# A change to a kernel

A Trainium2 kernel in Tile for eight cores. Each change is traced through the code before it is run; then its result is given, and at the end why.

## The inputs

From the reference program:

~~~python
D_MODEL = 1024
BATCH = 1
SEQ = 512
DEPTH = 1
DEC_BATCH = 1
DEC_SEQ = 512
PAST_LEN = 128
RET_HEADS = 4
RET_DK = 128
RET_DV = 256
RET_CHUNK = 128
ATT_GROUPS = ((128, 1), (512, 4), (2048, 16))
ATT_HEADS_PER_GROUP = 8
ATT_HEADS = ATT_HEADS_PER_GROUP * len(ATT_GROUPS)
ATT_DH = 64
N_EXPERTS = 16
EC_CAPACITY_FACTOR = 2
EXPERT_HIDDEN = 2048
ROPE_THETA = 10000.0
EPS = 1e-6
N_BRANCHES = 2
RQ = RET_HEADS * RET_DK
RV = RET_HEADS * RET_DV
AQ = ATT_HEADS * ATT_DH
A_OUT = ATT_HEADS_PER_GROUP * ATT_DH
IN_COLS = 2 * RQ + 2 * RV + 3 * AQ + N_BRANCHES * D_MODEL
kernel_name = "hybrid_retention_dilated_attn_ec_moe_encoder"
_drawn_inputs = setup_float32
def setup_float32(seed: int = 0) -> dict:
    key = jax.random.key(0)
    ks = jax.random.split(key, 20)
    f32 = jnp.float32
    def nrm(k, shape, scale):
        return jax.random.normal(k, shape, f32) * scale
    base_decay = jnp.log(1.0 - 2.0 ** (-5.0 - jnp.arange(RET_HEADS, dtype=f32)))
    return {
        "x_prompt": nrm(ks[0], (BATCH, SEQ, D_MODEL), 1.0),
        "x_sample": nrm(ks[1], (DEC_BATCH, DEC_SEQ, D_MODEL), 1.0),
        "norm_mix": 1.0 + nrm(ks[2], (DEPTH, D_MODEL), 0.02),
        "w_in": nrm(ks[3], (DEPTH, D_MODEL, IN_COLS), D_MODEL ** -0.5),
        "ret_log_decay_fwd": base_decay[None] * jnp.exp(nrm(ks[4], (DEPTH, RET_HEADS), 0.1)),
        "ret_log_decay_bwd": base_decay[None] * jnp.exp(nrm(ks[5], (DEPTH, RET_HEADS), 0.1)),
        "ret_norm": 1.0 + nrm(ks[6], (DEPTH, RV), 0.02),
        "w_ret_out": nrm(ks[7], (DEPTH, RV, D_MODEL), RV ** -0.5),
        "w_att_out": nrm(ks[8], (DEPTH, A_OUT, D_MODEL), A_OUT ** -0.5),
        "w_out": nrm(ks[9], (DEPTH, D_MODEL, D_MODEL), D_MODEL ** -0.5),
        "norm_ffn": 1.0 + nrm(ks[10], (DEPTH, D_MODEL), 0.02),
        "w_router": nrm(ks[11], (DEPTH, D_MODEL, N_EXPERTS), D_MODEL ** -0.5),
        "w_exp_gate": nrm(ks[12], (DEPTH, N_EXPERTS, D_MODEL, EXPERT_HIDDEN), D_MODEL ** -0.5),
        "w_exp_up": nrm(ks[13], (DEPTH, N_EXPERTS, D_MODEL, EXPERT_HIDDEN), D_MODEL ** -0.5),
        "w_exp_down": nrm(ks[14], (DEPTH, N_EXPERTS, EXPERT_HIDDEN, D_MODEL), EXPERT_HIDDEN ** -0.5),
        "norm_final": 1.0 + nrm(ks[15], (D_MODEL,), 0.02),
    }
def setup_float32(seed=0):
    import zlib
    import numpy as np
    out = dict(_drawn_inputs(seed))
    spreads = {}
    factors = {'norm_mix': 3.18, 'ret_norm': 4.974, 'norm_ffn': 3.349, 'norm_final': 2.857}
    for name, (base, spread) in spreads.items():
        noise = np.random.default_rng([zlib.crc32(name.encode()), seed]).standard_normal(out[name].shape)
        drawn = base * np.exp(spread * noise) if base else spread * noise
        out[name] = __import__('jax').numpy.asarray(drawn.astype(out[name].dtype))
    for name, factor in factors.items():
        out[name] = (out[name] * factor).astype(out[name].dtype)
    return out
def setup_inputs():
    return {k: jnp.asarray(v).astype(jnp.bfloat16) for k, v in setup_float32(0).items()}
~~~

## The kernel

This version passes the check below. Parts that the changes do not touch are left out, as marked.

~~~python
import math
import numpy as np
import concourse.bass as bass
from concourse import mybir
from concourse.libnrt import PhysicalAddress, get_dma_mask_from_physical, logical_to_physical_core_id
E8 = ("core_a", "core_b", "hbm")
BF = mybir.dt.bfloat16
F16 = mybir.dt.float16
F32 = mybir.dt.float32
I32 = mybir.dt.int32
ACT = mybir.ActivationFunctionType
ALU = mybir.AluOpType
AX = mybir.AxisListType
GROUPS = [list(range(8))]
EPS = 1e-6
def input_shard_spec():
    return {
        "w_exp_gate": (None, E8, None, None),
        "w_exp_up": (None, E8, None, None),
        "w_exp_down": (None, E8, None, None),
    }
def _tables():
# ... lines 23 to 44 left out
    m0 = np.abs(np.arange(256)[None, :] - 64 - p[:, None]) <= 64
    c["mask01"] = np.where(np.concatenate([m0, m1, m2, m0[:, :192]], 1), 0, -1e30).astype(bf)
    wneg = np.zeros((128, 128), np.float32)
    wneg[[0, 1, 64, 65]] = -1
    c["wneg"] = wneg.astype(bf)
    f = np.zeros((128, 64 + 64 + 128 + 16), np.float32)
    f[:, 256:264] = ((64 * (8 - np.arange(8)) - 1) / 64)[None, :]
    f[:, 264:272] = 255.5 / 64
    f[:, 0:64] = np.arange(64)[None, :]
    f[:, 64:128] = (p[:, None] % 64) == np.arange(64)[None, :]
    f[:, 128:256] = (p[:, None] // 64) == (pp[None, :] // 64)
    c["f32c"] = f
# ... lines 57 to 59 left out
def kernel(tc, ins, outs, dbg=None):
    nc = tc.nc
    pid = nc.partition_id()
# ... lines 63 to 69 left out
    with es, tc.manual_schedule(engines={mybir.EngineType.SP}):
        const = es.enter_context(tc.tile_pool(name="const", bufs=1))
        psum = es.enter_context(tc.tile_pool(name="psum", bufs=1, space=bass.MemoryType.PSUM))
        keep = es.enter_context(tc.tile_pool(name="keep", bufs=1))
        w1p = es.enter_context(tc.tile_pool(name="w1p", bufs=1))
        def mm_tile(name, shape=(128, 512), dt=F32):
            return psum.tile(list(shape), dt, name=name, tag="mm", bufs=6)
        def acc_tile(name):
            return psum.tile([128, 512], F32, name=name, tag="acc", bufs=2)
        T = {}
        def load_tab(pool, k, eng):
            a = tabs[k]
            T[k] = pool.tile(list(a.shape), dts[k], name="t_" + k)
            src = a.ap() if hasattr(a, "ap") and callable(a.ap) else a[:]
            eng.dma_start(out=T[k][:], in_=a[:])
        mhalf = const.tile([128, 1], F32, name="mhalf")
        nc.gpsimd.memset(mhalf[:], -0.5)
        hb = const.tile([128, 2, 32], BF, name="hb")
# ... lines 88 to 90 left out
        def rsqrt(t, eps):
            d = nc.gpsimd.tensor_scalar(out=t[:], in0=t[:], scalar1=eps, scalar2=None, op0=ALU.add)
            if pows:
                after(d, pows[-1])
            pows.append(nc.gpsimd.tensor_tensor(out=t[:], in0=t[:], in1=mhalf[:], op=ALU.pow))
        def after(inst, prev):
            tc.add_manual_dep(inst.ins, prev.ins.name, mybir.DependencyInfo(mybir.DependencyClass.NoSync, mybir.DependencyReason.SCHED_ONLY), reason="order of one engine's work")
        wz = const.tile([128, 512], BF, name="wz")
        nc.vector.memset(wz[:], 0.0)
        def warm_pe(n, prev=None):
            ps = mm_tile("ps_warm")
            for k in range(n):
                m = nc.tensor.matmul(ps[:], lhsT=wz[:, 0:128], rhs=wz[:], start=True, stop=True)
                if prev is not None:
                    after(m, prev)
        trig = {}
        def exchange(name, out, in_, **kw):
            with tc.collective(replica_groups=GROUPS, shared_outs=[out], sems=1, stream=name) as cc:
                inc = cc.remote_dma_broadcast_einops(out, in_, remote_sem=cc.sems[0], **kw)
                trig[name] = cc.last_trigger
                cc.wait_inc(cc.sems[0], inc, acquire=[out])
        x1 = keep.tile([128, 1024], F32, name="x1")
        gain_f = keep.tile([128, 1024], BF, name="gain_f")
        prob = keep.tile([128, 16], F32, name="prob")
        left = es.enter_context(contextlib.ExitStack())
        ring = left.enter_context(tc.tile_pool(name="ring", bufs=5))
        p2 = left.enter_context(tc.tile_pool(name="p2", bufs=1))
        right = es.enter_context(contextlib.ExitStack())
        mixp = right.enter_context(tc.tile_pool(name="mix", bufs=1, side="right", reuse_waits="tile"))
        att = left.enter_context(contextlib.ExitStack())
        attp = att.enter_context(tc.tile_pool(name="att", bufs=1))
        xin = [attp.tile([128, 2, 1024], BF, name=f"xin{i}") for i in range(4)]
        warm = const.tile([128, 1], F32, name="warm")
        nc.scalar.activation(out=warm[:], in_=mhalf[:], func=ACT.Exp)
        rows = mixp.tile([128, 1024], BF, name="rows")
# ... lines 126 to 128 left out
        ones = mixp.tile([128, 128], BF, name="ones")
        nc.gpsimd.memset(ones[:], 1.0)
        def load_x(i):
            for w, nm in enumerate(("x_prompt", "x_sample")):
                nc.sync.dma_start(out=xin[i][:, w, :], in_=ins[nm][0, i * 128:(i + 1) * 128, :], cond=(s_id == w))
        for i in range(3):
            load_x(i)
        gains = p2.tile([128, 2, 8], F32, name="gains")
        def gain_cols(n):
            ps = mm_tile("ps_gc", (128, 8))
            for k in range(8):
                nc.tensor.matmul(ps[:, k:k + 1], lhsT=rows[32 * n:32 * n + 1, k * 128:(k + 1) * 128], rhs=ones[32 * n:32 * n + 1, 0:1], start=True, stop=True)
            nc.vector.tensor_copy(out=gains[:, n, :], in_=ps[:])
        def gain_rows(n, dst):
            for h in range(2):
                ps = mm_tile("ps_gr")
                nc.tensor.matmul(ps[:], lhsT=ones[32 * n:32 * n + 1, :], rhs=rows[32 * n:32 * n + 1, h * 512:h * 512 + 512], start=True, stop=True)
                nc.scalar.activation(out=dst[:, h * 512:h * 512 + 512], in_=ps[:], func=ACT.Copy)
# ... lines 147 to 149 left out
        def unit(name):
            return ring.tile([128, 8, 512], BF, name=name, tag="wr", bufs=5)
        def wload(t, offs, w, js=None):
            for j, off in enumerate(offs):
                if js is None or j in js:
                    nc.sync.dma_start(out=t[:, :, j * w:j * w + w], in_=w_in[:, bass.ds(off, w)].rearrange("(k p) c -> p k c", p=128))
        def dload(t, src, n=512, gate=None):
            ds = []
            o = t[:] if n == 512 else t[:].rearrange("p k c -> p (k c)").rearrange("p (k c) -> p k c", c=n)
            kk = o.shape[1] // 2
            sv = src.rearrange("(k p) c -> p k c", p=128)
            for j in range(2):
                ds.append(nc.sync.dma_start(out=o[:, j * kk:j * kk + kk, :], in_=sv[:, j * kk:j * kk + kk, :]))
            if gate is not None:
                gated_by(ds[0], gate)
            return o
# ... lines 166 to 172 left out
        dist = mixp.tile([128, 896], F16, name="dist")
        iota_i = nc.gpsimd.iota(dist[:], pattern=[[1, 896]], base=-384, channel_multiplier=-1, allow_small_or_imprecise_dtypes=True)
        lg = mixp.tile([128, 2], BF, name="lg")
# ... lines 176 to 180 left out
        xown = p2.tile([128, 1024], BF, name="xown")
        nc.sync.dma_start(out=xown[0:64, :], in_=ins["x_prompt"][0, bass.ds(pid * 64, 64), :])
        nc.sync.dma_start(out=xown[64:128, :], in_=ins["x_sample"][0, bass.ds(pid * 64, 64), :])
        gret = mixp.tile([128, 2], BF, name="gret")
# ... lines 185 to 192 left out
        def wquarter(t, src, q):
            sv = src[:, q * 512:(q + 1) * 512].rearrange("(k p) c -> p k c", p=128)
            return [nc.sync.dma_start(out=t[:, 4 * j:4 * j + 4, q * 512:(q + 1) * 512], in_=sv[:, 4 * j:4 * j + 4, :]) for j in range(2)]
        def wdown(t, src, qs=range(8)):
            return [nc.sync.dma_start(out=t[:, 2 * q:2 * q + 2, :], in_=src[q * 256:(q + 1) * 256, :].rearrange("(k p) c -> p k c", p=128)) for q in qs]
        def gated_by(dma, name):
            mark = const.tile([1, 1], F32, name="mark_" + name)
            m = nc.gpsimd.memset(mark[:], 0.0)
            after(m, trig[name])
            tc.add_manual_dep(dma.ins, m.ins.name, mybir.DependencyInfo(mybir.DependencyClass.Sync, mybir.DependencyReason.DATA), reason="load queues behind the exchange")
        wgA = w1p.tile([128, 8, 2048], BF, name="wgA", tag="w1")
        for q in range(2):
            wquarter(wgA, ins["w_exp_gate"][0, 0], q)
        w_r = p2.tile([128, 8, 16], BF, name="w_r")
        nc.sync.dma_start(out=w_r[:], in_=ins["w_router"][0].rearrange("(k p) c -> p k c", p=128), allow_slow_non_contiguous=True)
        gain_2 = p2.tile([128, 1024], BF, name="gain_2")
# ... lines 209 to 215 left out
        hT = attp.tile([128, 8, 512], F16, name="hT")
        def row_scale(src):
            junk = p2.tile([128, 1024], BF, name="junk", tag="x1gg")
            ss = mixp.tile([128, 1], F32, name="ss", bufs=2)
            nc.scalar.activation(out=junk[:], in_=src, func=ACT.Square, scale=1.0 / 32, accum_out=ss[:])
            rsqrt(ss, EPS)
            return ss
        def norm_a(src):
            ss = row_scale(src)
            xn = mixp.tile([128, 1024], F16, name="xn", bufs=3)
            d = nc.vector.tensor_scalar(out=xn[:], in0=src, scalar1=ss[:], scalar2=None, op0=ALU.mult)
            return xn, d
        def norm_b(xn, dst):
            ps = mm_tile("pst", (128, 8, 128), F16)
            for k in range(8):
                nc.tensor.transpose(ps[:, k, :], xn[:, k * 128:(k + 1) * 128], T["id16"][:])
            return nc.vector.tensor_tensor(out=dst, in0=ps[:], in1=gmix.unsqueeze(2).to_broadcast([128, 8, 128]), op=ALU.mult)
        def xa(i):
            return norm_a(xin[i][:, bass.ds(s_id, 1), :].rearrange("p a d -> p (a d)"))
        def xb(i, xn):
            return norm_b(xn, hT[:, :, i * 128:(i + 1) * 128])
        rots = {}
        def rot_a(w, scale, name):
            ps = mm_tile("ps_" + name)
            for k in range(8):
                nc.tensor.matmul(ps[:], lhsT=w[:, k, :], rhs=hT[:, k, :], start=(k == 0), stop=(k == 7))
            xs = mixp.tile([128, 512], F16, name="rot_x", bufs=3)
            nc.scalar.activation(out=xs[:], in_=ps[:], func=ACT.Copy, scale=scale)
            rots[name] = xs
        def rot_b(tab, pi, name):
            xs = rots[name]
            t1 = mixp.tile([128, 512], F16, name="rot_a", bufs=2)
            nc.vector.tensor_tensor(out=t1[:], in0=xs[:], in1=T[tab][:, 0, :], op=ALU.mult)
            t2 = mixp.tile([128, 512], F16, name="rot_b", bufs=2)
# ... lines 250 to 257 left out
            o = (attp if name[0] == "a" else mixp).tile([128, 512], F16, name=name)
# ... lines 259 to 262 left out
        def qa(g):
            rot_a(aw[g][0][:, :, aw[g][1]:aw[g][1] + 128], 0.125, f"aq{g}")
        def ka(g):
            rot_a(aw[g][0][:, :, aw[g][1] + 128:aw[g][1] + 256], 1.0, f"ak{g}")
        def qb(g):
            qT[g] = rot_b("trig_a", 1, f"aq{g}")
        def kb(g):
            kT[g] = rot_b("trig_a", 1, f"ak{g}")
        rv = mixp.tile([128, 4, 256], F16, name="rv")
        gg = mixp.tile([128, 4, 256], F16, name="gg")
# ... lines 273 to 281 left out
        for i in range(4):
# ... lines 283 to 288 left out
            th = mixp.tile([128, 256], F32, name="th", bufs=2)
            nc.scalar.activation(out=th[:], in_=ps[:, 256:512], func=ACT.Tanh, scale=0.5)
            nc.vector.scalar_tensor_tensor(out=gg[:, i, :], in0=th[:], scalar=1.0, in1=ps[:, 256:512], op0=ALU.add, op1=ALU.mult)
        T["maskmax"] = attp.tile([128, 4, 512], BF, name="maskmax")
        after(nc.gpsimd.memset(T["maskmax"][:], 0.0), pows[-1])
        for sg in (1, -1):
# ... lines 295 to 297 left out
        dz = mixp.tile([128, 896], F32, name="dz", tag="dz")
        dec = mixp.tile([128, 896], F16, name="dec")
        nlg = mixp.tile([128, 2], F32, name="nlg")
        after(nc.vector.tensor_copy(out=nlg[:, 0:1], in_=lg[:, 0:1]), hT3)
        dn_ = mixp.tile([128, 896], F32, name="dneg", tag="sd")
        after(nc.vector.tensor_scalar(out=nlg[:, 1:2], in0=lg[:, 1:2], scalar1=-1.0, scalar2=None, op0=ALU.mult), hT3)
# ... lines 304 to 312 left out
        sd = mixp.tile([128, 4, 512], F16, name="sd", tag="sd")
# ... lines 314 to 319 left out
        gated = mixp.tile([128, 4, 256], F16, name="gated")
        for i in range(4):
# ... lines 322 to 324 left out
            junk = mixp.tile([128, 256], BF, name="junk2", bufs=2)
            ss = mixp.tile([128, 1], F32, name="ssr", bufs=2)
# ... lines 327 to 330 left out
        pre = p2.tile([128, 4], F32, name="pre")
# ... lines 332 to 337 left out
        rsend = mixp.tile([128, 2, 512], F16, name="rsend")
# ... lines 339 to 343 left out
        rrecv = p2.tile([128, 2, 8, 64], F16, name="rrecv")
# ... lines 345 to 347 left out
        w_rg = p2.tile([128, 8, 16], F16, name="w_rg")
# ... lines 349 to 352 left out
        gsend = p2.tile([128, 4, 512], F16, name="gsend", tag="gx")
        grecv = p2.tile([128, 4, 8, 64], F16, name="grecv")
        pend = {}
        def gate_half(c, j):
            gate_k(c, range(4 * j, 4 * j + 4))
        def gate_k(c, ks):
            if ks[0] == 0:
                pend[c] = acc_tile("ps_g") if c < 3 else mm_tile("ps_g3")
            ps = pend[c]
            for k in ks:
                nc.tensor.matmul(ps[:], lhsT=ug[:, k, c * 128:(c + 1) * 128], rhs=hT[:, k, :], start=(k == 0), stop=(k == 7))
            if ks[-1] == 7:
                d = nc.scalar.activation(out=gsend[:, c, :], in_=ps[:], func=ACT.Tanh, scale=0.5)
                if c == 3:
                    after(d, recx)
        def send_gates(name, cs):
            exchange(name, grecv[:, cs], gsend[:, cs, :].rearrange("p c (s t) -> p c s t", s=8), rearrange="R p c S t -> S p c R t")
        def v_half(i, j):
            if j == 0:
                pend["v", i] = acc_tile("ps_v")
            ps = pend["v", i]
            o, lt = (ps[:, 0:128], slice(i * 128, (i + 1) * 128)) if j == 0 else (ps[:, 128:384], slice(i, None, 4))
            rhs = slice(0, 128) if j == 0 else slice(128, 384)
            for k in range(8):
                nc.tensor.matmul(o, lhsT=hT[:, k, lt], rhs=uC[:, k, rhs], start=(k == 0), stop=(k == 7))
            if j == 1:
                for sl in range(2):
                    c = 64 * sl
                    nc.scalar.activation(out=va[i][:, :, sl, c:c + 64], in_=ps[:, 0:384].rearrange("p (g c) -> p g c", g=3)[:, :, c:c + 64], func=ACT.Copy)
# ... lines 382 to 387 left out
        w2p = es.enter_context(tc.tile_pool(name="w2p", bufs=1, side="right", reuse_waits="tile"))
        wuA = w2p.tile([128, 8, 2048], BF, name="wuA", tag="w2")
        w3a = es.enter_context(tc.tile_pool(name="w3a", bufs=1, side="right", reuse_waits="tile"))
        t_o1 = w3a.tile([128, 16, 512], BF, name="uo1", tag="big")[:, 0:8, :]
# ... lines 392 to 395 left out
        big = [attp.tile([128, 2048], F16, name=f"ptva{i}", tag=f"xin{i}") for i in range(4)]
# ... lines 397 to 399 left out
        mcol = attp.tile([128, 4, 2, 2], F32, name="mcol")
        fill = [(v_half, 0, 0), (v_half, 0, 1), (gate_half, 1, 0), (gate_half, 1, 1), (v_half, 1, 0), (v_half, 1, 1), (v_half, 2, 0), (v_half, 2, 1)]
        for a in range(4):
            for sl in range(2):
# ... lines 404 to 408 left out
                for h in range(2):
                    n = 512 if h == 0 else 256
                    junk = attp.tile([128, 512], BF, name="junk3", bufs=2)
# ... lines 412 to 415 left out
        min_ = attp.tile([128, 4, 128], BF, name="min_")
        after(nc.gpsimd.memset(min_[:], 0.0), pows[3])
        mf = attp.tile([128, 4, 2], F32, name="mf")
# ... lines 419 to 425 left out
        def pv(i, sl):
            lo, hi = max(0, 128 * i - 64), min(512, 128 * i + 192)
            for g in (1, 2, 0):
                if g == 0:
                    o, rr = po[sl][:, lo:hi], pts[i, sl][:, gofs[i][0]:gofs[i][0] + hi - lo]
                else:
                    o, rr = po[sl][:, i::4], pts[i, sl][:, gofs[i][g]:gofs[i][g] + 128]
                nc.tensor.matmul(o, lhsT=va[i][:, g, sl, :], rhs=rr, start=(i == 0 and g == 1), stop=(i == 3 and g == 0), skip_group_check=True)
        scs = {}
        def geom(i):
            lo, hi = max(0, 128 * i - 64), min(512, 128 * i + 192)
            n0 = hi - lo
            o12, o0, mo = (256, 0, 0) if i < 3 else (0, 256, 256)
            if i == 0:
                o12, mo = 192, 64
            gofs[i] = (o0, o12, o12 + 128)
            return lo, hi, n0, o0, mo
        def scores_qk(i):
            lo, hi, n0, o0, mo = geom(i)
            scs[i] = sc = [mm_tile(f"sc{sl}") for sl in range(2)]
            for sl in range(2):
                r = slice(64 * sl, 64 * sl + 64)
                for g in (1, 2):
                    o = slice(gofs[i][g], gofs[i][g] + 128)
                    nc.tensor.matmul(sc[sl][:, o], lhsT=kT[g][r, i::4], rhs=qT[g][r, i::4], start=(g == 1), stop=False, skip_group_check=True)
                o = slice(o0, o0 + n0)
                nc.tensor.matmul(sc[sl][:, o], lhsT=kT[0][r, 128 * i:128 * i + 128], rhs=qT[0][r, lo:hi], start=False, stop=False, skip_group_check=True)
        def scores(i):
# ... lines 454 to 464 left out
            for sl in range(2):
                pt = big[i][:, 512 * sl:512 * sl + 512]
                n = 256 + n0
                sx = attp.tile([128, 512], F32, name="sx", bufs=2)
# ... lines 469 to 474 left out
        mrow = attp.tile([128, 512], BF, name="mrow")
# ... lines 476 to 491 left out
        asend = attp.tile([128, 512], F16, name="asend")
        dn = attp.tile([128, 512], F32, name="dn")
        rec, RC = dn, 288
        after(nc.scalar.activation(out=warm[:], in_=mhalf[:], func=ACT.Ln, scale=-2.0), lastexp)
# ... lines 496 to 501 left out
        for cs in (slice(0, RC), slice(RC, 512)):
            for sl in range(2):
                num = slice(64 * sl, 64 * sl + 64)
                last = nc.vector.tensor_tensor(out=asend[num, cs], in0=po[sl][num, cs], in1=rec[num, cs], op=ALU.mult)
        arecv = p2.tile([128, 8, 64], F16, name="arecv")
        exchange("att", arecv[:], asend[:].rearrange("p (s t) -> p s t", s=8), rearrange="R p S t -> S p R t")
        att.close()
        w3p = es.enter_context(tc.tile_pool(name="w3p", bufs=1, side="right", reuse_waits="tile"))
        h2a = w3a.tile([128, 8, 1024], F16, name="h2a", tag="big")
        wdA = w3p.tile([128, 16, 1024], BF, name="wdA", tag="w3")
        for q in range(2, 4):
            d = wquarter(wuA, ins["w_exp_up"][0, 0], q)
            if q == 2:
                gated_by(d[0], "att")
        wdown(wdA, ins["w_exp_down"][0, 0], range(2))
        mt = p2.tile([128, 8, 128], F16, name="mt")
# ... lines 518 to 520 left out
        tc.add_manual_dep(trig["gateB"].ins, trig["att"].ins.name, mybir.DependencyInfo(mybir.DependencyClass.NoSync, mybir.DependencyReason.SCHED_ONLY), reason="the attention first")
        def branch(name, h, nk, lhs, rhs, g):
            ps = mm_tile(name, (128, 4, 128))
            for j in range(4):
                for k in range(nk):
                    nc.tensor.matmul(ps[:, j, :], lhsT=lhs(k, slice(j * 128, (j + 1) * 128)), rhs=rhs(k), start=(k == 0), stop=(k == nk - 1))
            u = p2.tile([128, 4, 128], F16, name=f"u{name}{h}")
            d = nc.vector.scalar_tensor_tensor(out=u[:], in0=grecv[:, :, 2 * g:2 * g + 2, :].rearrange("p c s t -> p c (s t)"), scalar=1.0, in1=ps[:], op0=ALU.add, op1=ALU.mult)
            after(d, last)
            return u
# ... lines 531 to 534 left out
        ssx = p2.tile([128, 3], F32, name="ssx")
        x1g = p2.tile([128, 1024], F16, name="x1g")
        h2T = p2.tile([128, 8, 128], F16, name="h2T")
        psr = acc_tile("ps_r")
        PO = ((0, 512), (512, 256), (768, 256))
# ... lines 540 to 544 left out
        xs = p2.tile([128, 1024], F32, name="xs", tag="gx")
        after(nc.vector.tensor_scalar(out=xs[:], in0=xown[:], scalar1=pre[:, 0:1], scalar2=None, op0=ALU.mult), last)
        for n, (c0, w) in enumerate(PO):
            hs = slice(c0, c0 + w)
            nc.vector.scalar_tensor_tensor(out=x1g[:, hs], in0=pso[n][:], scalar=pre[:, 3:4], in1=xs[:, hs], op0=ALU.mult, op1=ALU.add)
            junk = p2.tile([128, 512], BF, name="junk4")
# ... lines 551 to 558 left out
        rs = p2.tile([128, 2], F32, name="rs2")
# ... lines 560 to 562 left out
        nm = p2.tile([128, 1], F32, name="nm")
        nc.vector.tensor_reduce(out=nm[:], in_=psr[:, 0:16], axis=AX.X, op=ALU.max, negate=True)
        lt = p2.tile([128, 16], F32, name="lt")
        lt_i = nc.vector.tensor_scalar(out=lt[:], in0=psr[:, 0:16], scalar1=nm[:], scalar2=None, op0=ALU.add)
        x1gg = p2.tile([128, 1024], F16, name="x1gg", tag="x1gg")
        after(nc.vector.tensor_tensor(out=x1gg[:], in0=x1g[:], in1=gain_2[:], op=ALU.mult), lt_i)
        sm = p2.tile([128, 1], F32, name="sm")
        nc.scalar.activation(out=prob[:], in_=lt[:], func=ACT.Exp, scale=rs[:, 0:1], accum_out=sm[:])
        nc.vector.reciprocal(out=sm[:], in_=sm[:])
        d = nc.vector.tensor_scalar(out=prob[:], in0=prob[:], scalar1=sm[:], scalar2=1e-30, op0=ALU.mult, op1=ALU.max)
        for n, (c0, w) in enumerate(PO):
            hs = slice(c0, c0 + w)
            after(nc.vector.scalar_tensor_tensor(out=x1[:, hs], in0=pso[n][:], scalar=0.5, in1=xown[:, hs], op0=ALU.mult, op1=ALU.add), d)
        h2 = p2.tile([128, 1024], F16, name="h2")
        nc.scalar.activation(out=h2[:], in_=x1gg[:], func=ACT.Copy, scale=rs[:, 0:1])
        ac = keep.tile([128, 8, 2], F32, name="ac")
        exchange("aff", ac[:], prob[:].rearrange("p (s e) -> p s e", s=8), rearrange="R p S e -> S p R e")
        exchange("h2", h2a[:], h2[:], repeat="R p f -> S p R f")
        tc.add_manual_dep(trig["h2"].ins, trig["aff"].ins.name, mybir.DependencyInfo(mybir.DependencyClass.NoSync, mybir.DependencyReason.SCHED_ONLY), reason="the small exchange first")
        prs = []
        for e in range(2):
            prs.append(mm_tile(f"pr{e}", (128, 8, 32)))
            after(nc.tensor.matmul(prs[e][:], lhsT=T["f32c"][:, 128:256], rhs=T["f32c"][:, 256 + 8 * e:264 + 8 * e].unsqueeze(2).to_broadcast([128, 8, 32]), start=True, stop=False, skip_group_check=True), lastr)
        warm_pe(10, lastr)
        gated_by(wdown(wdA, ins["w_exp_down"][0, 0], range(2, 8))[0], "h2")
# ... lines 588 to 590 left out
        rp = es.enter_context(tc.tile_pool(name="rank", bufs=1, reuse_waits="tile"))
        key = rp.tile([128, 8, 2], F32, name="key")
# ... lines 593 to 595 left out
        rank = rp.tile([128, 8, 2], F32, name="rank")
        iota64, id2, bones = T["f32c"][:, 0:64], T["f32c"][:, 64:128], T["f32c"][:, 128:256]
        S = rp.tile([128, 8, 2, 64], F16, name="S", tag="S")
        def onehot(e):
            nc.vector.tensor_tensor(out=S[:, :, e, :], in0=iota64.unsqueeze(1).to_broadcast([128, 8, 64]),
                                    in1=rank[:, :, e:e + 1].to_broadcast([128, 8, 64]), op=ALU.is_equal)
        pks, rks = [], []
        for e in range(2):
            eng = nc.vector if e == 0 else nc.gpsimd
            ex = rp.tile([128, 8, 64], F32, name=f"ex{e}", tag="sg", bufs=2)
            eng.tensor_tensor(out=ex[:], in0=key[:, :, e:e + 1].to_broadcast([128, 8, 64]), in1=id2.unsqueeze(1).to_broadcast([128, 8, 64]), op=ALU.mult)
            pks.append(mm_tile(f"pk{e}"))
            nc.tensor.matmul(pks[e][:], lhsT=bones, rhs=ex[:].rearrange("p r t -> p (r t)"), start=True, stop=True)
            rks.append(rp.tile([128, 8], F32, name=f"rk{e}"))
        gx = [rp.tile([128, 1024], BF, name=f"gx{i}", tag="sg", bufs=2) for i in range(2)]
        GX = {}
        for i, rr in enumerate(((0, 1), (2, 3, 4, 7))):
            o = 0
            for r in rr:
# ... lines 615 to 617 left out
        cmp7 = rp.tile([128, 64], BF, name="cmp7")
        def compare(e, r, on_act):
            cs = slice(64 * r, 512)
            if on_act:
                i, g0 = GX[r]
                G = gx[i]
            elif r == 7:
                G, g0 = cmp7, 448
            else:
                G, g0 = rp.tile([128, 512], BF, name=f"cmp{e}", tag="jk0", bufs=4), 0
            gs = slice(64 * r - g0, 512 - g0)
            if on_act:
                nc.scalar.activation(out=G[:, gs], in_=pks[e][:, cs], func=ACT.Sign, scale=-1.0, bias=key[:, r, e:e + 1], accum_out=rks[e][:, r:r + 1])
            else:
                nc.vector.tensor_scalar(out=G[:, gs], in0=pks[e][:, cs], scalar1=key[:, r, e:e + 1], scalar2=0.0, op0=ALU.is_lt, op1=ALU.add, accum_out=rks[e][:, r:r + 1])
            for t in range(r + 1, 8):
                for s in range(2):
                    row = slice(64 * s, 64 * s + 64)
                    nc.tensor.matmul(prs[e][row, t, :], lhsT=G[row, 64 * t - g0:64 * t + 64 - g0], rhs=hb[row, on_act, :], start=False, stop=(t == 7 and r == 6), skip_group_check=True)
        for step in "w 00 w 01 w 02 10 w 03 04 05 06 11 07 rank0 12 13 14 15 16 17 rank1".split():
            if step == "w":
                warm_pe(1)
            elif step[:4] == "rank":
                e = int(step[4])
                nc.vector.scalar_tensor_tensor(out=rank[:, :, e], in0=rks[e][:], scalar=-1.0 if e == 0 else -0.5, in1=prs[e][:, :, 0], op0=ALU.mult, op1=ALU.add)
                onehot(e)
            else:
                compare(int(step[0]), int(step[1]), int(step[0] == "1"))
        wgB = rp.tile([128, 8, 2048], BF, name="wgB")
        wuB = rp.tile([128, 8, 2048], BF, name="wuB")
        for q in range(4):
            for t, nm in ((wgB, "w_exp_gate"), (wuB, "w_exp_up")):
                wquarter(t, ins[nm][0, 1], q)
        xsT = rp.tile([128, 2, 8, 2, 64], F16, name="xsT")
        for es_, hf in ((slice(0, 1), 0), (slice(0, 2), 1), (slice(1, 2), 0)):
            ne = es_.stop - es_.start
            pg = [mm_tile(f"pg{s}", (128, 4, ne, 64)) for s in range(2)]
            for d in range(4):
                dt = hf * 4 + d
                for r in range(8):
                    for s in range(2):
                        row = slice(64 * s, 64 * s + 64)
                        nc.tensor.matmul(pg[s][:, d, :, :], lhsT=h2a[row, r, dt * 128:(dt + 1) * 128], rhs=S[row, r, es_, :], start=(r == 0), stop=(r == 7))
            for s in range(2):
                for e in range(es_.start, es_.stop):
                    o, i_ = xsT[:, e, hf * 4:hf * 4 + 4, s if e == 0 else 1 - s, :], pg[s][:, :, e - es_.start, :]
                    if s == 0:
                        nc.vector.tensor_copy(out=o, in_=i_)
                    else:
                        nc.scalar.activation(out=o, in_=i_, func=ACT.Copy)
        cwT = rp.tile([128, 8, 128], F16, name="cwT")
        def combine_weights():
            rown = rp.tile([128, 8, 2], F32, name="rown")
            exchange("rank", rown[:], rank[:], rearrange="R p S e -> S p R e")
            return rown
        def combine_cols(rown):
            cw = rp.tile([128, 8, 128], F16, name="cw", tag="S")
            for s in range(2):
                row = slice(64 * s, 64 * s + 64)
                for e in range(2):
                    c = 64 * (e if s == 0 else 1 - e)
                    o = cw[row, :, c:c + 64]
                    nc.vector.tensor_tensor(out=o, in0=iota64[row].unsqueeze(1).to_broadcast([64, 8, 64]),
                                            in1=rown[row, :, e:e + 1].to_broadcast([64, 8, 64]), op=ALU.is_equal)
                    nc.vector.tensor_tensor(out=o, in0=o, in1=prob[row, e::2].unsqueeze(2).to_broadcast([64, 8, 64]), op=ALU.mult)
            return cw
        def combine_T(cw):
            for h in range(2):
                ps = mm_tile("ps_cw", (128, 4, 128), F16)
                for j in range(4):
                    nc.tensor.transpose(ps[:, j, :], cw[:, h * 4 + j, :], T["id16"][:])
                nc.vector.tensor_copy(out=cwT[:, h * 4:h * 4 + 4, :], in_=ps[:])
        PIECES = ((0, 256), (256, 256), (512, 256), (768, 128), (896, 128))
        def send_rows(name, e, oe, todo, gate=None):
# ... lines 692 to 698 left out
            with tc.collective(replica_groups=GROUPS, shared_outs=outs_, sems=1, stream=name) as cc:
                inc = 0
                for dst, src in plan:
                    inc += cc.remote_dma_broadcast_einops(dst, src, remote_sem=cc.sems[0], repeat="R p c f -> S p c R f")
                    if gate is not None:
                        tc.add_manual_dep(cc.last_trigger.ins, gate.ins.name, mybir.DependencyInfo(mybir.DependencyClass.Sync, mybir.DependencyReason.DATA), reason="the weights first")
                        gate = None
                cc.wait_inc(cc.sems[0], inc, acquire=outs_)
        for e in range(2):
            if e == 0:
# ... lines 709 to 712 left out
            hid = rp.tile([128, 16, 128], F16, name="hid", tag="hid")
            for q in range(4):
# ... lines 715 to 721 left out
                sg = rp.tile([128, 4, 128], F32, name="sg", tag="sg", bufs=2)
# ... lines 723 to 729 left out
            if e == 0:
                oab = [w3a.tile([128, 8192], F16, name="oa", tag="big"), w2p.tile([128, 8192], F16, name="ob", tag="w2")]
                oe = rp.tile([128, 1024], F16, name="oe0", tag="oe")
# ... lines 733 to 737 left out
                wdB = w1p.tile([128, 16, 1024], BF, name="wdB", tag="w1")
                gate = wdown(wdB, ins["w_exp_down"][0, 1])[1]
                send_rows("oe0", 0, oe, [(0, 3, 256), (768, 2, 128)], gate)
            else:
                oe = rp.tile([128, 1024], F16, name="oe1", tag="oe")
# ... lines 743 to 749 left out
        FINAL = ((0, 512, pys[0]), (512, 384, pys[1]), (896, 128, pys[2]))
        for c0, w in PIECES:
            b0, bw, py = [f for f in FINAL if f[0] <= c0 < f[0] + f[1]][0]
            for r in range(8):
                for s in range(2):
                    nc.tensor.matmul(py[64 * s:64 * s + 64, c0 - b0:c0 - b0 + w], lhsT=cwT[:, r, 64 * s:64 * s + 64],
                                     rhs=oab[s][:, 8 * c0 + r * w:8 * c0 + (r + 1) * w], start=(r == 0 and c0 == b0), stop=(r == 7), skip_group_check=True)
        ssf = rp.tile([128, 4], F32, name="ssf")
        fin = rp.tile([128, 1024], BF, name="fin", tag="S")
        rf = rp.tile([128, 1], F32, name="rf")
        for n, (c0, w, py) in enumerate(FINAL):
            hs = slice(c0, c0 + w)
            lastadd = nc.vector.tensor_tensor(out=x1[:, hs], in0=x1[:, hs], in1=py[:, 0:w], op=ALU.add)
            junk = rp.tile([128, 512], BF, name="junk7", tag="jk0", bufs=4)
            nc.scalar.activation(out=junk[:, 0:w], in_=x1[:, hs], func=ACT.Square, scale=1.0 / 32, accum_out=ssf[:, n:n + 1])
        for c0 in (0, 512):
            hs = slice(c0, c0 + 512)
            after(nc.vector.tensor_tensor(out=x1[:, hs], in0=x1[:, hs], in1=gain_f[:, hs], op=ALU.mult), lastadd)
        nc.gpsimd.tensor_scalar(out=ssf[:, 3:4], in0=ssf[:, 0:1], scalar1=ssf[:, 1:2], scalar2=EPS, op0=ALU.add, op1=ALU.add)
        nc.gpsimd.tensor_tensor(out=rf[:], in0=ssf[:, 3:4], in1=ssf[:, 2:3], op=ALU.add)
        nc.gpsimd.tensor_tensor(out=rf[:], in0=rf[:], in1=mhalf[:], op=ALU.pow)
        nc.scalar.activation(out=fin[:, 0:384], in_=x1[:, 0:384], func=ACT.Copy, scale=rf[:])
        nc.vector.tensor_scalar(out=fin[:, 384:1024], in0=x1[:, 384:1024], scalar1=rf[:], scalar2=None, op0=ALU.mult)
        fb = w3p.tile([128, 4, 8, 256], BF, name="fa", tag="w3")
        for s in range(2):
            nc.scalar.dma_start(out=outs[s][0, 0:64, :], in_=fin[64 * s:64 * s + 64, :], cond=(pid == 0))
        PC = [(q, s, slice(64 * s, 64 * s + 64)) for q in range(4) for s in range(2)]
        with tc.collective(replica_groups=GROUPS, shared_outs=[fb[:]], sems=8, stream="fin") as cc:
            for arm in tc.SwitchCoreId([mybir.EngineType.Pool], n=128):
                me = arm.logical % 8
                root = logical_to_physical_core_id(arm.logical - me, arm.node_id_4)
                to = PhysicalAddress.from_phys(root)
                for n, (q, s, row) in enumerate(PC):
                    if me != 0:
                        cc.remote_dma(fb[row, q, me, :], fin[row, q * 256:q * 256 + 256], remote_sem=cc.sems[n], pid=to.pnc, routing_id=to.rid,
                                      dma_engine_mask=get_dma_mask_from_physical(arm.pa.phys, root))
                if me == 0:
                    cc.wait_entry_barrier(synchronizes=[fb[:]])
                    src = [logical_to_physical_core_id(arm.logical + r, arm.node_id_4) for r in range(1, 8)]
                    inc = sum(bin(get_dma_mask_from_physical(p, root)).count("1") for p in src)
                    for n, (q, s, row) in enumerate(PC):
                        cc.wait_inc(cc.sems[n], inc, acquire=[fb[row, q, 1:8, :]])
        for q, s, row in PC:
            nc.sync.dma_start(out=outs[s][0].rearrange("(r p) d -> p r d", p=64)[:, 1:8, q * 256:q * 256 + 256], in_=fb[row, q, 1:8, :], cond=(pid == 0))
~~~

## The check

Each version is built for the chip and then run in the instruction-level simulator with its race detector on. The run must end, and the outputs must be finite and agree with the reference within bounds. A version can fail by a data race, a semaphore race, a deadlock, NaN or inf, wrong values, a read of memory that it has not written, or a refusal by the build. The simulator fills memory that was never written with NaN and refuses most reads of bytes that still belong to an earlier tile. Tile gives a tile its slot at its first write; tiles of one tag take their slots in the order in which the code first writes them, while other ready work may be reordered; a deadlock over slots is found when the kernel is built. The race detector takes semaphore waits and drains, with what follows from them, as order. Queue order serves between TensorE's matmuls and transposes, except in the row-tile case below; on another engine it does not order a compute instruction's write after an earlier compute instruction's read, whatever the distance. It also counts as data races, when nothing orders them, two engines on one PSUM bank and 32-partition quadrant, reads included; two matmuls from different row tiles of one tiling mode into one bank and quadrant; and two Pool instructions in which different Q7 cores both read or both write the same 16 partitions, the cores being counted from each operand's start partition. A wait on an engine's compute instruction covers its earlier compute instructions. Most reads of SBUF or PSUM bytes last written under another tensor's name are refused, padding included.

## Change 1, to the kernel above

~~~diff
--- before.py
+++ after.py
@@ -48,7 +48,8 @@
     wneg[[0, 1, 64, 65]] = -1
     c["wneg"] = wneg.astype(bf)
     f = np.zeros((128, 64 + 64 + 128 + 16), np.float32)
-    f[:, 256:264] = ((64 * (8 - np.arange(8)) - 1) / 64)[None, :]
+    f[:, 256:264] = ((64 * (8 - np.arange(8)) - 1 + 32) / 64)[None, :]
+    f[:, 256] = 255.5 / 64
     f[:, 264:272] = 255.5 / 64
     f[:, 0:64] = np.arange(64)[None, :]
     f[:, 64:128] = (p[:, None] % 64) == np.arange(64)[None, :]
@@ -95,6 +96,7 @@
             pows.append(nc.gpsimd.tensor_tensor(out=t[:], in0=t[:], in1=mhalf[:], op=ALU.pow))
         def after(inst, prev):
             tc.add_manual_dep(inst.ins, prev.ins.name, mybir.DependencyInfo(mybir.DependencyClass.NoSync, mybir.DependencyReason.SCHED_ONLY), reason="order of one engine's work")
+            return inst
         wz = const.tile([128, 512], BF, name="wz")
         nc.vector.memset(wz[:], 0.0)
         def warm_pe(n, prev=None):
@@ -507,7 +509,7 @@
         exchange("att", arecv[:], asend[:].rearrange("p (s t) -> p s t", s=8), rearrange="R p S t -> S p R t")
         att.close()
         w3p = es.enter_context(tc.tile_pool(name="w3p", bufs=1, side="right", reuse_waits="tile"))
-        h2a = w3a.tile([128, 8, 1024], F16, name="h2a", tag="big")
+        h2a = w3a.tile([128, 2, 8, 512], F16, name="h2a", tag="big")
         wdA = w3p.tile([128, 16, 1024], BF, name="wdA", tag="w3")
         for q in range(2, 4):
             d = wquarter(wuA, ins["w_exp_up"][0, 0], q)
@@ -573,12 +575,20 @@
         for n, (c0, w) in enumerate(PO):
             hs = slice(c0, c0 + w)
             after(nc.vector.scalar_tensor_tensor(out=x1[:, hs], in0=pso[n][:], scalar=0.5, in1=xown[:, hs], op0=ALU.mult, op1=ALU.add), d)
-        h2 = p2.tile([128, 1024], F16, name="h2")
-        nc.scalar.activation(out=h2[:], in_=x1gg[:], func=ACT.Copy, scale=rs[:, 0:1])
+        h2 = [p2.tile([128, 512], F16, name=f"h2{h}") for h in range(2)]
+        for h in range(2):
+            nc.scalar.activation(out=h2[h][:], in_=x1gg[:, h * 512:h * 512 + 512], func=ACT.Copy, scale=rs[:, 0:1])
         ac = keep.tile([128, 8, 2], F32, name="ac")
         exchange("aff", ac[:], prob[:].rearrange("p (s e) -> p s e", s=8), rearrange="R p S e -> S p R e")
-        exchange("h2", h2a[:], h2[:], repeat="R p f -> S p R f")
-        tc.add_manual_dep(trig["h2"].ins, trig["aff"].ins.name, mybir.DependencyInfo(mybir.DependencyClass.NoSync, mybir.DependencyReason.SCHED_ONLY), reason="the small exchange first")
+        with tc.collective(replica_groups=GROUPS, shared_outs=[h2a[:]], sems=2, stream="h2") as cc:
+            incs, th = [], []
+            for h in range(2):
+                incs.append(cc.remote_dma_broadcast_einops(h2a[:, h], h2[h][:], remote_sem=cc.sems[h], repeat="R p f -> S p R f"))
+                th.append(cc.last_trigger)
+            for h in range(2):
+                cc.wait_inc(cc.sems[h], incs[h], acquire=[h2a[:, h]])
+        trig["h2"] = th[1]
+        tc.add_manual_dep(th[0].ins, trig["aff"].ins.name, mybir.DependencyInfo(mybir.DependencyClass.NoSync, mybir.DependencyReason.SCHED_ONLY), reason="the small exchange first")
         prs = []
         for e in range(2):
             prs.append(mm_tile(f"pr{e}", (128, 8, 32)))
@@ -603,9 +613,11 @@
         for e in range(2):
             eng = nc.vector if e == 0 else nc.gpsimd
             ex = rp.tile([128, 8, 64], F32, name=f"ex{e}", tag="sg", bufs=2)
-            eng.tensor_tensor(out=ex[:], in0=key[:, :, e:e + 1].to_broadcast([128, 8, 64]), in1=id2.unsqueeze(1).to_broadcast([128, 8, 64]), op=ALU.mult)
             pks.append(mm_tile(f"pk{e}"))
-            nc.tensor.matmul(pks[e][:], lhsT=bones, rhs=ex[:].rearrange("p r t -> p (r t)"), start=True, stop=True)
+            for b0, b1 in ((4, 8), (0, 4)) if e == 0 else ((0, 8),):
+                nb = b1 - b0
+                eng.tensor_tensor(out=ex[:, b0:b1], in0=key[:, b0:b1, e:e + 1].to_broadcast([128, nb, 64]), in1=id2.unsqueeze(1).to_broadcast([128, nb, 64]), op=ALU.mult)
+                nc.tensor.matmul(pks[e][:, 64 * b0:64 * b1], lhsT=bones, rhs=ex[:, b0:b1].rearrange("p r t -> p (r t)"), start=True, stop=True, skip_group_check=True)
             rks.append(rp.tile([128, 8], F32, name=f"rk{e}"))
         gx = [rp.tile([128, 1024], BF, name=f"gx{i}", tag="sg", bufs=2) for i in range(2)]
         GX = {}
@@ -616,9 +628,11 @@
                 o += 512 - 64 * r
         GX[5], GX[6] = (0, 320), (0, 192)
         cmp7 = rp.tile([128, 64], BF, name="cmp7")
-        def compare(e, r, on_act):
+        made = {}
+        def compare(e, r):
             cs = slice(64 * r, 512)
-            if on_act:
+            on_act = e == 1 or r == 0
+            if e == 1:
                 i, g0 = GX[r]
                 G = gx[i]
             elif r == 7:
@@ -628,36 +642,48 @@
             gs = slice(64 * r - g0, 512 - g0)
             if on_act:
                 nc.scalar.activation(out=G[:, gs], in_=pks[e][:, cs], func=ACT.Sign, scale=-1.0, bias=key[:, r, e:e + 1], accum_out=rks[e][:, r:r + 1])
+                if e == 0:
+                    nc.gpsimd.tensor_scalar(out=rks[e][:, r:r + 1], in0=rks[e][:, r:r + 1], scalar1=0.5, scalar2=None, op0=ALU.mult)
             else:
                 nc.vector.tensor_scalar(out=G[:, gs], in0=pks[e][:, cs], scalar1=key[:, r, e:e + 1], scalar2=0.0, op0=ALU.is_lt, op1=ALU.add, accum_out=rks[e][:, r:r + 1])
+            made[e, r] = G, g0, int(on_act)
+        def columns(e, r):
+            G, g0, half = made[e, r]
             for t in range(r + 1, 8):
                 for s in range(2):
                     row = slice(64 * s, 64 * s + 64)
-                    nc.tensor.matmul(prs[e][row, t, :], lhsT=G[row, 64 * t - g0:64 * t + 64 - g0], rhs=hb[row, on_act, :], start=False, stop=(t == 7 and r == 6), skip_group_check=True)
-        for step in "w 00 w 01 w 02 10 w 03 04 05 06 11 07 rank0 12 13 14 15 16 17 rank1".split():
+                    nc.tensor.matmul(prs[e][row, t, :], lhsT=G[row, 64 * t - g0:64 * t + 64 - g0], rhs=hb[row, half, :], start=False, stop=(t == 7 and r == 6), skip_group_check=True)
+        def rank_of(e):
+            nc.vector.scalar_tensor_tensor(out=rank[:, :, e], in0=rks[e][:], scalar=-1.0 if e == 0 else -0.5, in1=prs[e][:, :, 0], op0=ALU.mult, op1=ALU.add)
+            onehot(e)
+        for step in "w 04 05 w 00 01 w 02 10 03 w 07 06".split():
             if step == "w":
                 warm_pe(1)
-            elif step[:4] == "rank":
-                e = int(step[4])
-                nc.vector.scalar_tensor_tensor(out=rank[:, :, e], in0=rks[e][:], scalar=-1.0 if e == 0 else -0.5, in1=prs[e][:, :, 0], op0=ALU.mult, op1=ALU.add)
-                onehot(e)
             else:
-                compare(int(step[0]), int(step[1]), int(step[0] == "1"))
+                compare(int(step[0]), int(step[1]))
+                columns(int(step[0]), int(step[1]))
+        rank_of(0)
+        for r in range(1, 8):
+            compare(1, r)
         wgB = rp.tile([128, 8, 2048], BF, name="wgB")
         wuB = rp.tile([128, 8, 2048], BF, name="wuB")
         for q in range(4):
             for t, nm in ((wgB, "w_exp_gate"), (wuB, "w_exp_up")):
                 wquarter(t, ins[nm][0, 1], q)
         xsT = rp.tile([128, 2, 8, 2, 64], F16, name="xsT")
-        for es_, hf in ((slice(0, 1), 0), (slice(0, 2), 1), (slice(1, 2), 0)):
+        for n, (es_, hf) in enumerate(((slice(0, 1), 0), (slice(0, 2), 1), (slice(1, 2), 0))):
             ne = es_.stop - es_.start
             pg = [mm_tile(f"pg{s}", (128, 4, ne, 64)) for s in range(2)]
             for d in range(4):
-                dt = hf * 4 + d
                 for r in range(8):
                     for s in range(2):
                         row = slice(64 * s, 64 * s + 64)
-                        nc.tensor.matmul(pg[s][:, d, :, :], lhsT=h2a[row, r, dt * 128:(dt + 1) * 128], rhs=S[row, r, es_, :], start=(r == 0), stop=(r == 7))
+                        nc.tensor.matmul(pg[s][:, d, :, :], lhsT=h2a[row, hf, r, d * 128:(d + 1) * 128], rhs=S[row, r, es_, :], start=(r == 0), stop=(r == 7))
+                if n == 0 and d in (1, 2):
+                    for r in (range(1, 5) if d == 1 else (5, 6)):
+                        columns(1, r)
+                    if d == 2:
+                        rank_of(1)
             for s in range(2):
                 for e in range(es_.start, es_.stop):
                     o, i_ = xsT[:, e, hf * 4:hf * 4 + 4, s if e == 0 else 1 - s, :], pg[s][:, :, e - es_.start, :]
@@ -757,37 +783,50 @@
         ssf = rp.tile([128, 4], F32, name="ssf")
         fin = rp.tile([128, 1024], BF, name="fin", tag="S")
         rf = rp.tile([128, 1], F32, name="rf")
-        for n, (c0, w, py) in enumerate(FINAL):
-            hs = slice(c0, c0 + w)
-            lastadd = nc.vector.tensor_tensor(out=x1[:, hs], in0=x1[:, hs], in1=py[:, 0:w], op=ALU.add)
+        xg = [rp.tile([128, 512], F32, name=f"xg{h}", tag="sg", bufs=2) for h in range(2)]
+        def add(n):
+            c0, w, py = FINAL[n]
+            return nc.vector.tensor_tensor(out=x1[:, c0:c0 + w], in0=x1[:, c0:c0 + w], in1=py[:, 0:w], op=ALU.add)
+        def square(n):
+            c0, w, _ = FINAL[n]
             junk = rp.tile([128, 512], BF, name="junk7", tag="jk0", bufs=4)
-            nc.scalar.activation(out=junk[:, 0:w], in_=x1[:, hs], func=ACT.Square, scale=1.0 / 32, accum_out=ssf[:, n:n + 1])
-        for c0 in (0, 512):
-            hs = slice(c0, c0 + 512)
-            after(nc.vector.tensor_tensor(out=x1[:, hs], in0=x1[:, hs], in1=gain_f[:, hs], op=ALU.mult), lastadd)
-        nc.gpsimd.tensor_scalar(out=ssf[:, 3:4], in0=ssf[:, 0:1], scalar1=ssf[:, 1:2], scalar2=EPS, op0=ALU.add, op1=ALU.add)
-        nc.gpsimd.tensor_tensor(out=rf[:], in0=ssf[:, 3:4], in1=ssf[:, 2:3], op=ALU.add)
-        nc.gpsimd.tensor_tensor(out=rf[:], in0=rf[:], in1=mhalf[:], op=ALU.pow)
-        nc.scalar.activation(out=fin[:, 0:384], in_=x1[:, 0:384], func=ACT.Copy, scale=rf[:])
-        nc.vector.tensor_scalar(out=fin[:, 384:1024], in0=x1[:, 384:1024], scalar1=rf[:], scalar2=None, op0=ALU.mult)
-        fb = w3p.tile([128, 4, 8, 256], BF, name="fa", tag="w3")
+            nc.scalar.activation(out=junk[:, 0:w], in_=x1[:, c0:c0 + w], func=ACT.Square, scale=1.0 / 32, accum_out=ssf[:, n:n + 1])
+        def gain(h, d):
+            return after(nc.vector.tensor_tensor(out=xg[h][:], in0=x1[:, h * 512:h * 512 + 512], in1=gain_f[:, h * 512:h * 512 + 512], op=ALU.mult), d)
+        d = add(0)
+        square(0)
+        d = gain(0, d)
+        d = after(add(1), d)
+        square(1)
+        d = after(add(2), d)
+        junk = rp.tile([128, 512], BF, name="junk8", tag="jk0", bufs=4)
+        d = after(nc.vector.scalar_tensor_tensor(out=junk[:, 0:128], in0=x1[:, 896:1024], scalar=1.0 / 1024, in1=x1[:, 896:1024], op0=ALU.mult, op1=ALU.mult, accum_out=ssf[:, 2:3]), d)
+        gain(1, d)
+        nc.gpsimd.tensor_scalar(out=ssf[:, 3:4], in0=ssf[:, 0:1], scalar1=ssf[:, 2:3], scalar2=EPS, op0=ALU.add, op1=ALU.add)
+        nc.gpsimd.tensor_scalar(out=rf[:], in0=ssf[:, 1:2], scalar1=ssf[:, 3:4], scalar2=-0.5, op0=ALU.add, op1=ALU.pow)
+        nc.scalar.activation(out=fin[:, 0:384], in_=xg[0][:, 0:384], func=ACT.Copy, scale=rf[:])
+        nc.vector.tensor_scalar(out=fin[:, 384:512], in0=xg[0][:, 384:512], scalar1=rf[:], scalar2=None, op0=ALU.mult)
+        nc.vector.tensor_scalar(out=fin[:, 512:1024], in0=xg[1][:], scalar1=rf[:], scalar2=None, op0=ALU.mult)
+        fb = w3p.tile([128, 8192], BF, name="fa", tag="w3")
         for s in range(2):
             nc.scalar.dma_start(out=outs[s][0, 0:64, :], in_=fin[64 * s:64 * s + 64, :], cond=(pid == 0))
-        PC = [(q, s, slice(64 * s, 64 * s + 64)) for q in range(4) for s in range(2)]
-        with tc.collective(replica_groups=GROUPS, shared_outs=[fb[:]], sems=8, stream="fin") as cc:
+        PC = [(c0, w, s, slice(64 * s, 64 * s + 64)) for c0, w in ((0, 256), (256, 384), (640, 384)) for s in range(2)]
+        def part(c0, w, row, r0, r1):
+            return fb[row, 8 * c0 + r0 * w:8 * c0 + r1 * w]
+        with tc.collective(replica_groups=GROUPS, shared_outs=[fb[:]], sems=6, stream="fin") as cc:
             for arm in tc.SwitchCoreId([mybir.EngineType.Pool], n=128):
                 me = arm.logical % 8
                 root = logical_to_physical_core_id(arm.logical - me, arm.node_id_4)
                 to = PhysicalAddress.from_phys(root)
-                for n, (q, s, row) in enumerate(PC):
+                for n, (c0, w, s, row) in enumerate(PC):
                     if me != 0:
-                        cc.remote_dma(fb[row, q, me, :], fin[row, q * 256:q * 256 + 256], remote_sem=cc.sems[n], pid=to.pnc, routing_id=to.rid,
+                        cc.remote_dma(part(c0, w, row, me, me + 1), fin[row, c0:c0 + w], remote_sem=cc.sems[n], pid=to.pnc, routing_id=to.rid,
                                       dma_engine_mask=get_dma_mask_from_physical(arm.pa.phys, root))
                 if me == 0:
                     cc.wait_entry_barrier(synchronizes=[fb[:]])
                     src = [logical_to_physical_core_id(arm.logical + r, arm.node_id_4) for r in range(1, 8)]
                     inc = sum(bin(get_dma_mask_from_physical(p, root)).count("1") for p in src)
-                    for n, (q, s, row) in enumerate(PC):
-                        cc.wait_inc(cc.sems[n], inc, acquire=[fb[row, q, 1:8, :]])
-        for q, s, row in PC:
-            nc.sync.dma_start(out=outs[s][0].rearrange("(r p) d -> p r d", p=64)[:, 1:8, q * 256:q * 256 + 256], in_=fb[row, q, 1:8, :], cond=(pid == 0))
+                    for n, (c0, w, s, row) in enumerate(PC):
+                        cc.wait_inc(cc.sems[n], inc, acquire=[part(c0, w, row, 1, 8)])
+        for c0, w, s, row in PC:
+            nc.sync.dma_start(out=outs[s][0].rearrange("(r p) d -> p r d", p=64)[:, 1:8, c0:c0 + w], in_=part(c0, w, row, 1, 8).rearrange("p (r f) -> p r f", f=w), cond=(pid == 0))
~~~

### Trace

1. Hunks in order.
- `_tables`: `f[:, 256:264]` gains 32/64, and column 256 becomes 255.5/64.
- `after` returns `inst`.
- `h2a` becomes `[128, 2, 8, 512]`, tag "big".
- `h2` becomes two `[128, 512]` tiles. Its exchange becomes one collective with two semaphores.
- `ex0` and `pk0` are made in halves.
- `compare` is split from `columns`. Block 0 of expert 0 moves to ScalarE with a Pool halving of `rks[0][:, 0:1]`.
- The step order changes. Expert 1's `columns` for r=1 to 6 move into the gather loop at n=0, d=1 and d=2.
- Tail: `xg` on tag "sg", a VectorE square for the last 128 columns, and one Pool add-and-pow.
- `fb` becomes flat, with 6 pieces and 6 semaphores.

2. Does the constant still give integer ranks? `bones` sums 64 rows, so `prs[0]` starts at 64(8-r)-1+32 for r≥1 and 255.5 for r=0. Expert 1 uses -0.5 and 255.5: own blocks give 32(8-r)-0.5-0.5·sum, earlier blocks 32r+0.5·sum, total base 255.5. That fixes `hb[:, 1]` at 0.5 and `hb[:, 0]` at 1.
- Expert 0, r=0: 511 signs plus a self sign of 0 give an odd sum. The Pool line halves it, and 255.5 minus a half-integer is an integer.
- Expert 0, t=3: block 0 adds 0.5·(sum of 64 signs), which is (count greater) minus 32. The +32 cancels it.
- `made[e, r]` stores `int(on_act)`, so (0,0) takes `hb[:, 1]` and (0,1) takes `hb[:, 0]`. The arithmetic is exact. An exact tie would give a half rank, but it would do so for expert 1 too; the line that forms `key` is left out.

3. `rks` coverage: "04 05 00 01 02 03 07 06" writes all eight columns of `rks[0]`. "10" and then r=1..7 write all of `rks[1]`. The halving reads bytes that ScalarE's `accum_out` wrote, and `rank_of(0)` reads after it; Tile tracks these SBUF accesses. A single Pool instruction works on partitions 0-127 in place, so each core touches its own 16.

4. Is `pk0` complete before it is read? Trip 1 writes columns 256:512, trip 2 columns 0:256, both `start=True`. The second clears the bank's written bits, not its data, as the Trainium skill's PSUM page states, and nothing accumulates there. `compare(0,4)` reads 256:512 and `compare(0,0)` reads 0:512, both later in the code.

5. Can ScalarE and VectorE collide on `pk0`? `compare(0,0)` reads the bank on ScalarE while 05 and 01 read it on VectorE, and the PSUM page counts read against read as a collision. Both are accesses of one tensor by two engines, and Tile serializes any same-bank pair of two engines within a tensor. That also orders the second-half matmul against `compare(0,4)`. The cost is time only.

6. Does `gx` survive until the delayed `columns`? `gx[0]` holds r=0 and r=1, 512+448=960 elements; `gx[1]` holds r=2, 3, 4 and 7, 384+320+256+64=1024. The assigning lines are left out, but the sizes follow from `o += 512 - 64 * r`. `GX[5]` = (0, 320) writes 0:192 and `GX[6]` = (0, 192) writes 192:320. Both overwrite only r=0's range, which `columns(1, 0)` reads in step "10", before `compare(1, 5)`; Tile orders that write after the read. r=1 at 512:960 is untouched, so `columns(1, 1)` at d=1 reads its own data.

7. Accumulation on `prs[1]`: the full start matmul set the bits over all 256 columns, and every later matmul has `start=False`. `stop` falls on r=6, t=7, which is last for both experts. The interleaved `pg` starts clear other banks only. For row tile s the output is partitions 64s to 64s+63, so the two row tiles never share a bank and quadrant.

8. Are six "mm" slots enough? Before n=0 the live tiles are `prs0`, `prs1`, `pk0`, `pk1` and one warm tile, which has no reader. `pg0` and `pg1` make at most six. At n=1 two more are needed; `prs0` and `pk0` end with `rank_of(0)`, which depends on nothing in n=1. The last `columns(1, ·)` and `rank_of(1)` stand before n=1 in the code. No cycle follows.

9. "sg" order: `ex0`, `ex1`, `gx0`, `gx1`, the `sg` tiles, `xg0`, `xg1`, each 2048 bytes. "jk0" takes seven `cmp0` tiles, each read at once, and later the junk tiles, in four slots. No pool grows.

10. The h2 exchange: each `h2[h]` is 512 wide and `h2a[:, h]` is `[128, 8, 512]`, matching "R p f -> S p R f". Each half has its own semaphore and increment, and `wait_inc` acquires that half, so an arrival of half 1 cannot satisfy half 0. `gated_by(..., "h2")` finds `th[1]`, set before its use. The gather reads `h2a[row, hf, r, d*128:...]`, which is old column 512·hf+128·d. The first trip of n=0 needs half 0; n=1 needs half 1; both are acquired.

11. The tail. `add(0)` covers 0:512, `add(1)` 512:896, `add(2)` 896:1024. `xg[0]` follows `add(0)`; `xg[1]` follows `add(2)` through the `after` chain, which runs in code order and makes no loop. ScalarE squares the unscaled `x1`; the gain now goes to `xg`. `1/1024` equals (1/32)². `ssf[:, 2:3]` depends on `scalar_tensor_tensor` taking `accum_out` and summing; no printed line uses that form, so it stays an open point. Pool forms ssf0+ssf2+EPS and then (ssf1+that)^-0.5. The printed pow runs as `tensor_tensor`; the `tensor_scalar` form with an immediate exponent is a second open point, and the Trainium skill does not say. Both operands are SBUF fp32 from partition 0. `fin` is covered by 0:384, 384:512 and 512:1024.

12. `fb`: pieces occupy 0:2048, 2048:5120 and 5120:8192. For c0=256, me=7, the range is 2048+2688=4736 to 5120. Six `PC` entries match `sems=6`, each with seven senders, as `inc` counts. The store reads r=1..7 only, 7·384=2688 elements split by f=384, and the output slice has the same shape. Core 0's own rows come from `fin`.

13. Weighing: no race, slot cycle or unwritten read was found. The riskiest access is ScalarE's new read of `pk0` beside VectorE's, closed by Tile's same-bank serialization within a tensor. What remains is whether the builder accepts the two new operand forms in step 11. The forecast is that the version passes, with a build refusal as the main alternative.

Verdict before the run: it passes the check (chance of passing: 77 in 100).

### Result

The version was refused by the build.

~~~text
AssertionError: tensor_scalar on nc.gpsimd: op0=add and op1=pow must each be one of bypass, add, subtract, mult, max, min, is_equal, is_gt, is_ge, is_le, is_lt, the Pool engine's TENSOR_SCALAR op set (neuron-cc: NCC_IXCG966 "Instruction engine check failed (Pool)"; a bit-vector op pair is a Vector-engine-only form there, NCC_IBIR766). not_equal and the bit-vector ops run on nc.vector.tensor_scalar; divide, pow, mod and abs_max on neither engine's tensor_scalar
~~~

## Trying a fix

Step 11 of the trace left the pow with an immediate exponent as an open point; the message closes it. The refused line is the one that forms `rf[:]` with `scalar2=-0.5, op0=ALU.add, op1=ALU.pow`: pow is outside the Pool op set for `tensor_scalar`. A repair can take pow through `tensor_tensor` with `mhalf`.

~~~diff
--- before.py
+++ after.py
@@ -804,5 +804,6 @@
         gain(1, d)
         nc.gpsimd.tensor_scalar(out=ssf[:, 3:4], in0=ssf[:, 0:1], scalar1=ssf[:, 2:3], scalar2=EPS, op0=ALU.add, op1=ALU.add)
-        nc.gpsimd.tensor_scalar(out=rf[:], in0=ssf[:, 1:2], scalar1=ssf[:, 3:4], scalar2=-0.5, op0=ALU.add, op1=ALU.pow)
+        nc.gpsimd.tensor_tensor(out=rf[:], in0=ssf[:, 1:2], in1=ssf[:, 3:4], op=ALU.add)
+        nc.gpsimd.tensor_tensor(out=rf[:], in0=rf[:], in1=mhalf[:], op=ALU.pow)
         nc.scalar.activation(out=fin[:, 0:384], in_=xg[0][:, 0:384], func=ACT.Copy, scale=rf[:])
         nc.vector.tensor_scalar(out=fin[:, 384:512], in0=xg[0][:, 384:512], scalar1=rf[:], scalar2=None, op0=ALU.mult)
~~~

The two `tensor_tensor` forms, add and pow with `mhalf`, stood on Pool in the passing kernel, and `mhalf` holds -0.5, so the value is the same. No tile or slot is added. The other Pool `tensor_scalar` lines use add or mult only. The remaining risk is a fault that the refusal hid: `accum_out` on `scalar_tensor_tensor`, the rebuilt ranking order, or the new collectives, none of which has run yet. Chance of passing: 77 in 100.

The patched version passed the check.

The run confirms that the refused instruction was the whole fault: with the split line the patched version builds and passes the check, though it was not run on a chip. The patch cures the fault. It gives up one part of the change, the single Pool add-and-pow, and keeps the rest.

## Why change 1 failed

The rule comes from the build's message: each op of a Pool `tensor_scalar` has to be in that instruction's own set, whatever the Pool engine takes in another instruction. Before the change the power was a `tensor_tensor` whose exponent came from the tile `mhalf`, so this set never applied to it. Values, order and memory play no part.

On a chip. The build refuses this version, so no program exists and nothing reaches a chip.

The trace in hindsight. Step 11 reached the right line and left it open, and step 13 named a build refusal as the main alternative but forecast a pass. That forecast leaned on Pool taking in `tensor_scalar` an op that it takes in `tensor_tensor`.

The printed code gave a hint, though not the rule. `rsqrt` uses `tensor_scalar` for the add alone, then a separate `tensor_tensor` with `mhalf` for `ALU.pow`. The old tail also kept the power in its own `tensor_tensor`.

The other open point of step 11, `accum_out` on `scalar_tensor_tensor`, stands unchanged in the patched version and was accepted. Steps 8 and 9, on the "mm" slots and the seven `cmp0` tiles, hold; the six of step 8 leave out the warm tile, which nobody reads and whose slot is free after its matmul.

To carry over. When a change writes a `tensor_scalar`, fused or new, check each op against the set that this instruction accepts on that engine: `pow`, accepted in a Pool `tensor_tensor`, is refused in a Pool `tensor_scalar`, and by the message in a VectorE one too, so moving the line to `nc.vector` would not mend it.
